# A change to a kernel

A Trainium2 kernel in Tile. Each change is traced through the code before it is run; then its result is given, and at the end why.

## The inputs

From the reference program:

~~~python
D_MODEL = 1024
BATCH = 1
SEQ = 2048
DEPTH = 2
N_A = DEPTH // 2
N_B = DEPTH - N_A
PLE_DIM = 256
EPS = 1e-6
ROPE_THETA = 10000.0
A_HEADS = 4
A_DQK = 128
A_DV = 256
A_QK = A_HEADS * A_DQK
A_VW = A_HEADS * A_DV
A_CONV = 4
A_CHUNK = 64
A_COLS = 2 * A_QK + 3 * A_VW + 2 * A_HEADS
B_KV_HEADS = 4
B_HD = 128
DILATED_GROUPS = ((128, 1), (512, 4), (2048, 16))
B_GROUPS = len(DILATED_GROUPS)
B_QW = B_GROUPS * B_KV_HEADS * B_HD
B_VW = B_KV_HEADS * B_HD
B_COLS = B_QW + B_VW
Q_BLOCK = 128
kernel_name = "yoco_mlstm_dilated_swa_ple"
_drawn_inputs = setup_inputs
def setup_inputs(seed: int = 0) -> dict:
    key = jax.random.key(seed)
    ks = jax.random.split(key, 24)
    nrm = jax.random.normal
    f32 = jnp.float32
    x = nrm(ks[0], (BATCH, SEQ, D_MODEL), f32)
    p = nrm(ks[1], (DEPTH, BATCH, SEQ, PLE_DIM), f32)
    norm_a = 1.0 + 0.05 * nrm(ks[2], (N_A, D_MODEL), f32)
    w_in_a = nrm(ks[3], (N_A, D_MODEL, A_COLS), f32) * D_MODEL ** -0.5
    conv_a = nrm(ks[4], (N_A, A_CONV, 2 * A_QK), f32) * A_CONV ** -0.5
    b_i = 0.1 * nrm(ks[5], (N_A, A_HEADS), f32)
    b_f = jnp.linspace(3.0, 6.0, A_HEADS, dtype=f32)[None, :] + 0.1 * nrm(ks[6], (N_A, A_HEADS), f32)
    b_gate_a = jnp.concatenate([b_i, b_f], axis=-1)
    hnorm_a = 1.0 + 0.05 * nrm(ks[7], (N_A, A_VW), f32)
    w_out_a = nrm(ks[8], (N_A, A_VW, D_MODEL), f32) * A_VW ** -0.5
    norm_kv = 1.0 + 0.05 * nrm(ks[9], (D_MODEL,), f32)
    w_kv = nrm(ks[10], (D_MODEL, 2 * B_VW), f32) * D_MODEL ** -0.5
    knorm = 1.0 + 0.05 * nrm(ks[11], (B_HD,), f32)
    norm_b = 1.0 + 0.05 * nrm(ks[12], (N_B, D_MODEL), f32)
    w_in_b = nrm(ks[13], (N_B, D_MODEL, B_COLS), f32) * D_MODEL ** -0.5
    qnorm_b = 1.0 + 0.05 * nrm(ks[14], (N_B, B_HD), f32)
    w_out_b = nrm(ks[15], (N_B, B_VW, D_MODEL), f32) * B_VW ** -0.5
    ple_norm = 1.0 + 0.05 * nrm(ks[16], (DEPTH, D_MODEL), f32)
    w_ple_gate = nrm(ks[17], (DEPTH, D_MODEL, D_MODEL), f32) * D_MODEL ** -0.5
    w_ple = nrm(ks[18], (DEPTH, PLE_DIM, D_MODEL), f32) * PLE_DIM ** -0.5
    return {"x": x, "p": p, "norm_a": norm_a, "w_in_a": w_in_a, "conv_a": conv_a,
            "b_gate_a": b_gate_a, "hnorm_a": hnorm_a, "w_out_a": w_out_a,
            "norm_kv": norm_kv, "w_kv": w_kv, "knorm": knorm,
            "norm_b": norm_b, "w_in_b": w_in_b, "qnorm_b": qnorm_b, "w_out_b": w_out_b,
            "ple_norm": ple_norm, "w_ple_gate": w_ple_gate, "w_ple": w_ple}
def setup_inputs(seed=0):
    import zlib
    import numpy as np
    out = dict(_drawn_inputs(seed))
    spreads = {}
    factors = {'norm_kv': 8.0, 'knorm': 8.0, 'norm_b': 8.0, 'qnorm_b': 8.0, 'ple_norm': 5.356}
    for name, (base, spread) in spreads.items():
        noise = np.random.default_rng([zlib.crc32(name.encode()), seed]).standard_normal(out[name].shape)
        drawn = base * np.exp(spread * noise) if base else spread * noise
        out[name] = __import__('jax').numpy.asarray(drawn.astype(out[name].dtype))
    for name, factor in factors.items():
        out[name] = (out[name] * factor).astype(out[name].dtype)
    return out
~~~

## The kernel

This version passes the check below.

~~~python
from contextlib import ExitStack
import concourse.bass as bass
import concourse.tile as tile
from concourse import bass_utils, mybir
from concourse.masks import make_identity
from concourse._compat import with_exitstack
F32 = mybir.dt.float32
F32R = mybir.dt.float32r
BF16 = mybir.dt.bfloat16
AF = mybir.ActivationFunctionType
ALU = mybir.AluOpType
P = 128
SEQ = 2048
DM = 1024
T = 512
NT = T // P
NG = SEQ // T
KD = DM // P
NH = 4
DV = 256
EPS = 1e-6
ZN = 344
BIG = 1.0e30
PRE = 400
@with_exitstack
def trunk_kernel(ctx: ExitStack, tc: tile.TileContext, I: dict, O: dict, upto: int = 9):
    nc = tc.nc
    out = O["out"]
    const = ctx.enter_context(tc.tile_pool(name="const", bufs=1))
    dram = ctx.enter_context(tc.tile_pool(name="dram", bufs=1, space=bass.MemoryType.DRAM))
    psum = ctx.enter_context(tc.tile_pool(name="psum", bufs=8, space=bass.MemoryType.PSUM))
    wp = ctx.enter_context(tc.tile_pool(name="wp", bufs=1))
    xp = ctx.enter_context(tc.tile_pool(name="xp", bufs=12))
    tm = ctx.enter_context(tc.tile_pool(name="tm", bufs=2))
    sm = ctx.enter_context(tc.tile_pool(name="sm", bufs=2))
    def bank():
        return psum.tile([P, 512], F32, name="bank", tag="bank")
    ident = const.tile([P, P], F32, name="ident")
    make_identity(nc, ident)
    ones = const.tile([P, P], F32, name="ones")
    nc.vector.memset(ones, 1.0)
    mhalf = const.tile([P, 4], F32, name="mhalf")
    nc.vector.memset(mhalf, -0.5)
    gam = const.tile([P, 6, KD], F32, name="gam")
    nc.sync.dma_start(gam, I["gam"])
    G_A, G_H, G_KV, G_B, G_P = 0, 1, 2, 3, 4
    convw = const.tile([P, KD, 4], F32, name="convw")
    nc.sync.dma_start(convw, I["conv"])
    bgate = const.tile([P, 8], F32, name="bgate")
    nc.sync.dma_start(bgate, I["bgate"].broadcast_to([P, 8]))
    qkg = const.tile([P, 2, P], F32, name="qkg")
    nc.sync.dma_start(qkg, I["qkg"].broadcast_to([P, 2 * P]).rearrange("p (a d) -> p a d", a=2))
    masks = const.tile([P, 3, P], F32, name="masks")
    nc.sync.dma_start(masks, I["masks"])
    def scratch(name, shape):
        return O[name] if name in O else dram.tile(shape, F32, name=name)
    h2d = scratch("h2d", [NG, KD, P, T])
    kd = scratch("kd", [SEQ, 512])
    vd = scratch("vd", [SEQ, 512])
    qd = scratch("qd", [SEQ, 1536])
    zd = scratch("zd", [SEQ, 512])
    o1d = scratch("o1d", [SEQ, 520])
    o2d = scratch("o2d", [SEQ, 520])
    rowd = dram.tile([NG * NT, NH, 2, P], F32, name="rowd")
    def split(dst_h, dst_l, src, scale):
        nc.scalar.mul(dst_h, src, scale)
        if isinstance(scale, float) and scale == 1.0:
            nc.vector.tensor_tensor(dst_l, src, dst_h.bitcast(F32), op=ALU.subtract)
        else:
            nc.vector.scalar_tensor_tensor(
                dst_l, src, scale, dst_h.bitcast(F32), op0=ALU.mult, op1=ALU.subtract)
    def raw_piece(src, n):
        raw = wp.tile([P, n], F32, name="wraw", tag="wraw", bufs=5)
        nc.sync.dma_start(raw, src)
        return raw
    side = []
    def pump():
        while side:
            try:
                next(side[0])
                return
            except StopIteration:
                side.pop(0)
    def drain():
        while side:
            pump()
    def weights(src, n, scale):
        raw = raw_piece(src, n)
        wh = wp.tile([P, n], F32R, name="wh", tag="wh", bufs=5)
        wl = wp.tile([P, n], F32R, name="wl", tag="wl", bufs=5)
        split(wh, wl, raw, scale)
        return wh, wl
    def project(src, n, nk, X, feat, scale=None, hooks={}, order=None):
        acc = [bank() for _ in range(NT)]
        order = order or range(nk)
        for step, k in enumerate(order):
            xh, xl = X[k]
            sc = 1.0 if scale is None else scale if isinstance(scale, float) else scale[:, k:k + 1]
            with tc.high_priority(offset=PRE):
                wh, wl = weights(src[k], n, sc)
            for i in range(NT):
                cs = slice(i * P, (i + 1) * P)
                for j, (w, x) in enumerate(((wh, xh), (wl, xh), (wh, xl))):
                    first = step == 0 and j == 0
                    last = step == nk - 1 and j == 2
                    if feat:
                        nc.tensor.matmul(acc[i], w[:, cs], x, start=first, stop=last)
                    else:
                        nc.tensor.matmul(acc[i][:, :n], x[:, cs], w, start=first, stop=last)
            if step in hooks:
                hooks[step]()
            pump()
        return acc
    def new_x():
        return (xp.tile([P, T], F32R, name="xh", tag="xh"), xp.tile([P, T], F32R, name="xl", tag="xl"))
    def transposed(tiles, nk, scale, order=None):
        X = {}
        for k in order or range(nk):
            tp = bank()
            for t in range(NT):
                nc.tensor.transpose(tp[:, t * P:(t + 1) * P], tiles[t][:, k * P:(k + 1) * P], ident)
            X[k] = new_x()
            split(*X[k], tp, scale[:, k:k + 1] if scale is not None else 1.0)
        return X
    def rsqrt(dst, src, mul, n):
        t = sm.tile([P, 4], F32, name="rsq", tag="rsq", bufs=4)
        nc.vector.tensor_scalar(t[:, :n], src, mul, EPS, op0=ALU.mult, op1=ALU.add)
        nc.gpsimd.tensor_tensor(dst, t[:, :n], mhalf[:, :n], op=ALU.pow)
    def sumsq(dst, src):
        jk = sm.tile([P, 512], BF16, name="jk", tag="jk", bufs=1)
        n = src.shape[-1]
        nc.scalar.activation(jk[:, :n], src, AF.Square, accum_out=dst)
    def pj(n=512):
        return sm.tile([P, n], F32, name="pj", tag="pj", bufs=8)
    def squares(acc, k, src):
        if k == 0:
            nc.scalar.activation(acc, src, AF.Square)
        else:
            sq = sm.tile([P, T], F32, name="sq", tag="sq", bufs=2)
            nc.scalar.activation(sq, src, AF.Square)
            nc.gpsimd.tensor_tensor(acc, acc, sq, op=ALU.add)
    def new_acc():
        return sm.tile([P, T], F32, name="acc", tag="acc", bufs=2)
    def token_rstd(acc):
        ps = bank()
        for t in range(NT):
            nc.tensor.matmul(ps[:, t:t + 1], acc[:, t * P:(t + 1) * P], ones[:, 0:1], start=True, stop=True)
        r = sm.tile([P, NT], F32, name="rst", tag="rst", bufs=4)
        rsqrt(r, ps[:, 0:NT], 1.0 / DM, NT)
        return r
    def row_rstd(rst):
        ps = bank()
        for t in range(NT):
            dg = sm.tile([P, P], F32, name="dg", tag="dg", bufs=1)
            nc.vector.tensor_scalar_mul(dg, ident, rst[:, t:t + 1])
            nc.tensor.matmul(ps[:, t * P:(t + 1) * P], ones, dg, start=True, stop=True)
        rb = sm.tile([P, T], F32, name="rb", tag="rb", bufs=1)
        nc.scalar.copy(rb, ps)
        return rb
    def tok(g):
        return slice(g * T, (g + 1) * T)
    def mix_out(src, nk, X, res, l, order=None):
        h = tm.tile([P, KD, T], F32, name="h", tag="v", bufs=1)
        for k in range(KD):
            nc.sync.dma_start(h[:, k], res[k])
        sq = new_acc()
        X2 = []
        for grp in range(2):
            acc = project(src[grp], 512, nk, X, True, order=order)
            for i in range(NT):
                k = grp * NT + i
                nc.vector.tensor_tensor(h[:, k], acc[i], h[:, k], op=ALU.add)
                X2.append(new_x())
                split(*X2[k], h[:, k], gam[:, G_P + l, k:k + 1])
                squares(sq, k, h[:, k])
        return h, X2, sq
    def ple(l, g, h, X, sq, done):
        pT = []
        for k in range(2):
            with tc.high_priority(offset=PRE):
                praw = raw_piece(I["pT"][l, g, k], T)
                pT.append(new_x())
                split(*pT[k], praw, 1.0)
        st = {}
        hooks = {4: lambda: st.update(r=token_rstd(sq)), 6: lambda: st.update(rb=row_rstd(st["r"]))}
        for grp in range(2):
            acc = project(I["w_pg"][l, grp], 512, 8, X, True, hooks=hooks if grp == 0 else {})
            rb = st["rb"]
            ths = []
            for i in range(NT):
                th = pj()
                nc.vector.tensor_tensor(th, acc[i], rb, op=ALU.mult)
                nc.scalar.activation(th, th, AF.Tanh, scale=0.5)
                ths.append(th)
            acc = project(I["w_p"][l, grp], 512, 2, pT, True, 0.5)
            for i in range(NT):
                k = grp * NT + i
                nc.vector.scalar_tensor_tensor(ths[i], ths[i], 1.0, acc[i], op0=ALU.add, op1=ALU.mult)
                nc.vector.tensor_tensor(h[:, k], h[:, k], ths[i], op=ALU.add)
                done(k, h[:, k])
    pa = ExitStack()
    ap = pa.enter_context(tc.tile_pool(name="ap", bufs=1))
    tail = ap.tile([P, KD, 3], F32, name="tail")
    nc.vector.memset(tail, 0.0)
    cstate = ap.tile([P, NH, DV + 1], F32, name="cstate")
    nc.vector.memset(cstate, 0.0)
    mcar = ap.tile([NH, 1], F32, name="mcar")
    nc.vector.memset(mcar, 0.0)
    CQK = 0.25 * P ** -0.5
    def a_in(g):
        X = []
        sq = new_acc()
        for k in range(KD):
            with tc.high_priority(offset=PRE):
                raw = raw_piece(I["xT"][g, k], T)
                X.append(new_x())
                split(*X[k], raw, gam[:, G_A, k:k + 1])
                squares(sq, k, raw)
        st = {}
        hooks = {1: lambda: st.update(r=token_rstd(sq)), 4: lambda: st.update(rb=row_rstd(st["r"]))}
        qk = ap.tile([P, 2 * NH, T], F32, name="qk", tag="qk", bufs=1)
        for s, seg in enumerate(("q", "k")):
            acc = project(I["w_" + seg], 512, 8, X, True, hooks=hooks if s == 0 else {})
            rst, rb = st["r"], st["rb"]
            for i in range(NH):
                ct = s * NH + i
                u = pj(T + 3)
                nc.vector.tensor_copy(u[:, 0:3], tail[:, ct])
                nc.vector.tensor_tensor(u[:, 3:], acc[i], rb, op=ALU.mult)
                nc.vector.tensor_copy(tail[:, ct], u[:, T:])
                cv = pj()
                nc.vector.tensor_scalar_mul(cv, u[:, 0:T], convw[:, ct, 0:1])
                for j in range(1, 4):
                    nc.vector.scalar_tensor_tensor(
                        cv, u[:, j:j + T], convw[:, ct, j:j + 1], cv, op0=ALU.mult, op1=ALU.add)
                nc.scalar.activation(u[:, 0:T], cv, AF.Tanh, scale=0.5)
                nc.vector.scalar_tensor_tensor(qk[:, ct], u[:, 0:T], 1.0, cv, op0=ALU.add, op1=ALU.mult)
        half = sm.tile([P, NT], F32, name="halfa", tag="halfa", bufs=2)
        nc.vector.tensor_scalar_mul(half, rst, 0.5)
        z = ap.tile([P, NT, DM], F32, name="z", tag="z", bufs=1)
        ga = sm.tile([P, NT, 8], F32, name="ga", tag="ga", bufs=2)
        def zproj(grp):
            acc = project(I["w_z"][grp], ZN, 8, X, False)
            w = ZN if grp < 2 else ZN - 8
            c0 = grp * ZN
            for t in range(NT):
                nc.scalar.activation(z[:, t, c0:c0 + w], acc[t][:, :w], AF.Tanh, scale=half[:, t:t + 1])
                nc.vector.scalar_tensor_tensor(
                    z[:, t, c0:c0 + w], z[:, t, c0:c0 + w], 1.0, acc[t][:, :w], op0=ALU.add, op1=ALU.mult)
                if grp == 2:
                    nc.vector.scalar_tensor_tensor(
                        ga[:, t], acc[t][:, w:ZN], rst[:, t:t + 1], bgate, op0=ALU.mult, op1=ALU.add)
        zproj(2)
        log_forget(ga)
        pre = []
        side.extend(mlstm_pre(pre, qk, t, g * NT + t, ga[:, t]) for t in range(NT))
        v = tm.tile([P, NT, NH, DV + 1], F32, name="v", tag="v", bufs=1)
        nc.vector.memset(v[:, :, :, DV:], 1.0)
        for grp in range(2):
            acc = project(I["w_v"][grp], 512, 8, X, False)
            for t in range(NT):
                nc.scalar.mul(v[:, t, 2 * grp:2 * grp + 2, 0:DV],
                              acc[t].rearrange("p (h d) -> p h d", h=2), rst[:, t:t + 1])
        o = ap.tile([P, NT, DM], F32, name="o", tag="qk", bufs=1)
        def seq(hp):
            side.extend(mlstm(pre[t], v[:, t], o[:, t], rst[:, t:t + 1], hp) for t in range(NT))
        for grp in range(2):
            if grp == 1:
                drain()
                seq(0)
            acc = project(I["w_o"][grp], 512, 8, X, False)
            cs = slice(grp * 512, grp * 512 + 512)
            for t in range(NT):
                nc.scalar.activation(o[:, t, cs], acc[t], AF.Tanh, scale=half[:, t:t + 1])
                nc.gpsimd.tensor_scalar_add(o[:, t, cs], o[:, t, cs], 1.0)
        drain()
        seq(1)
        zproj(0)
        drain()
        def times(c0, c1):
            for t in range(NT):
                nc.vector.tensor_tensor(z[:, t, c0:c1], z[:, t, c0:c1], o[:, t, c0:c1], op=ALU.mult)
        times(0, ZN)
        times(2 * ZN, DM)
        zproj(1)
        times(ZN, 2 * ZN)
        return z
    def log_forget(ga):
        f = ga[:, :, 4:8]
        def st(name):
            return sm.tile([P, NT, NH], F32, name=name, tag=name, bufs=1)
        e, s, s2, pl = st("ge"), st("gs"), st("gs2"), st("gp")
        nc.vector.scalar_tensor_tensor(e, f, -1.0, f, op0=ALU.mult, op1=ALU.max)
        nc.scalar.activation(e, e, AF.Exp, scale=-1.0)
        nc.vector.tensor_scalar_add(s, e, 2.0)
        nc.vector.reciprocal(s, s)
        nc.vector.tensor_tensor(s, s, e, op=ALU.mult)
        nc.vector.tensor_tensor(s2, s, s, op=ALU.mult)
        nc.vector.tensor_scalar_mul(pl, s2, 1.0 / 17.0)
        for n in (15, 13, 11, 9, 7, 5, 3):
            nc.vector.scalar_tensor_tensor(pl, pl, 1.0 / n, s2, op0=ALU.add, op1=ALU.mult)
        nc.vector.scalar_tensor_tensor(pl, pl, 1.0, s, op0=ALU.add, op1=ALU.mult)
        nc.vector.tensor_scalar_min(f, f, 0.0)
        nc.vector.scalar_tensor_tensor(f, pl, -2.0, f, op0=ALU.mult, op1=ALU.add)
    def ml():
        return ap.tile([P, NH, P], F32, name="ml", tag="ml", bufs=13)
    def mlstm_pre(pre, qk, t, n, ga):
        ts_ = slice(t * P, (t + 1) * P)
        pg = bank()
        nc.tensor.transpose(pg[0:NH, 0:P], ga[:, 0:4], ident)
        nc.tensor.transpose(pg[0:NH, P:2 * P], ga[:, 4:8], ident)
        def rt(name):
            return ap.tile([NH, P], F32, name=name, tag=name, bufs=1)
        b, a, wr, gr = rt("rb_"), rt("ra_"), rt("rw_"), rt("rg_")
        rows = ap.tile([NH, 2, P], F32, name="rows", tag="rows", bufs=1)
        A, IR = rows[:, 0], rows[:, 1]
        nc.vector.tensor_tensor_scan(b, ones[0:NH], pg[0:NH, P:2 * P], 0.0, op0=ALU.mult, op1=ALU.add)
        nc.vector.tensor_tensor(a, pg[0:NH, 0:P], b, op=ALU.subtract)
        nc.vector.tensor_tensor_scan(A, ones[0:NH], a, mcar, op0=ALU.mult, op1=ALU.max)
        nc.vector.tensor_scalar(IR, A, mcar, None, op0=ALU.subtract)
        nc.scalar.activation(IR, IR, AF.Exp, scale=-1.0)
        nc.sync.dma_start(rowd[n], rows)
        br = ap.tile([P, NH, 2, P], F32, name="br", tag="br", bufs=2)
        nc.sync.dma_start(br.rearrange("p h a s -> p (h a s)"),
                          rowd[n:n + 1].rearrange("n h a s -> n (h a s)").broadcast_to([P, NH * 2 * P]))
        nc.vector.tensor_scalar(wr, a, A[:, P - 1:P], None, op0=ALU.subtract)
        nc.scalar.activation(wr, wr, AF.Exp)
        nc.vector.tensor_tensor(gr, A, b, op=ALU.add)
        nc.vector.tensor_copy(mcar, gr[:, P - 1:P])
        nc.vector.tensor_scalar_max(gr, gr, -88.0)
        nc.scalar.activation(gr, gr, AF.Exp, scale=-1.0)
        yield
        yield
        cp = bank()
        for j, r in enumerate((a, wr, gr)):
            nc.tensor.transpose(cp[:, j * NH:(j + 1) * NH], r, ident[0:NH, 0:NH])
        cols = sm.tile([P, 3, NH], F32, name="cols", tag="cols", bufs=5)
        nc.vector.tensor_copy(cols, cp[:, :3 * NH].rearrange("p (n h) -> p n h", n=3))
        AB, IB = br[:, :, 0], br[:, :, 1]
        kp = bank()
        for h in range(NH):
            nc.tensor.transpose(kp[:, h * P:(h + 1) * P], qk[:, NH + h, ts_], ident)
        kt = ml()
        nc.vector.scalar_tensor_tensor(
            kt, kp.rearrange("p (h s) -> p h s", h=NH), CQK,
            cols[:, 1].unsqueeze(2).broadcast_to([P, NH, P]), op0=ALU.mult, op1=ALU.mult)
        yield
        ed = ml()
        for h in range(NH):
            nc.vector.scalar_tensor_tensor(
                ed[:, h], AB[:, h], cols[:, 0, h:h + 1], masks[:, 2], op0=ALU.subtract, op1=ALU.max)
        nc.scalar.activation(ed, ed, AF.Exp, scale=-1.0)
        qi = ml()
        nc.gpsimd.tensor_tensor(qi, qk[:, 0:NH, ts_], IB, op=ALU.mult)
        dec = sm.tile([P, NH], F32, name="dec", tag="dec", bufs=5)
        nc.gpsimd.tensor_copy(dec, IB[:, :, P - 1])
        sp = bank()
        for h in range(NH):
            nc.tensor.matmul(sp[:, h * P:(h + 1) * P], qk[:, NH + h, ts_], qk[:, h, ts_], start=True, stop=True)
        wt = ml()
        nc.vector.scalar_tensor_tensor(
            wt, sp.rearrange("p (h s) -> p h s", h=NH), CQK, ed, op0=ALU.mult, op1=ALU.mult)
        pre.append((wt, qi, kt, dec, cols))
        yield
    def mlstm(pre, v, o, rst, hp):
        wt, qi, kt, dec, cols = pre
        dn = sm.tile([P, NH], F32, name="dn", tag="dn", bufs=2)
        ss = sm.tile([P, 2], F32, name="ssm", tag="ssm", bufs=2)
        for h in (2 * hp, 2 * hp + 1):
            np_ = bank()
            nc.tensor.matmul(np_[:, :DV + 1], wt[:, h], v[:, h], start=True, stop=False)
            nc.tensor.matmul(np_[:, :DV + 1], qi[:, h], cstate[:, h], start=False, stop=True)
            up = bank()
            nc.tensor.matmul(up[:, :DV + 1], kt[:, h], v[:, h], start=True, stop=True)
            nc.vector.scalar_tensor_tensor(
                cstate[:, h], cstate[:, h], dec[:, h:h + 1], up[:, :DV + 1], op0=ALU.mult, op1=ALU.add)
            nc.scalar.activation(dn[:, h:h + 1], np_[:, DV:DV + 1], AF.Abs)
            nc.vector.tensor_tensor(dn[:, h:h + 1], dn[:, h:h + 1], cols[:, 2, h:h + 1], op=ALU.max)
            nc.vector.reciprocal(dn[:, h:h + 1], dn[:, h:h + 1])
            hc = slice(h * DV, (h + 1) * DV)
            nc.vector.scalar_tensor_tensor(
                o[:, hc], np_[:, 0:DV], dn[:, h:h + 1], o[:, hc], op0=ALU.mult, op1=ALU.mult)
            sumsq(ss[:, h - 2 * hp:h - 2 * hp + 1], o[:, hc])
            yield
        rr = sm.tile([P, 2], F32, name="rr", tag="rr", bufs=4)
        rsqrt(rr, ss, 0.25 / DV, 2)
        nc.vector.tensor_scalar(rr, rr, rst, 0.25, op0=ALU.mult, op1=ALU.mult)
        for h in (2 * hp, 2 * hp + 1):
            hc = slice(h * DV, (h + 1) * DV)
            nc.vector.tensor_scalar(o[:, hc], o[:, hc], rr[:, h - 2 * hp:h - 2 * hp + 1], None, op0=ALU.mult)
    def a_out(g, y):
        order = (0, 1, 6, 7, 2, 3, 4, 5)
        X = transposed([y[:, t] for t in range(NT)], KD, gam[:, G_H], order)
        h, X, sq = mix_out(I["w_out_a"], 8, X, I["xT"][g], 0, order)
        sq2 = new_acc()
        X2 = []
        def done(k, hk):
            X2.append(new_x())
            split(*X2[k], hk, 1.0)
            squares(sq2, k, hk)
            nc.sync.dma_start(h2d[g, k], hk)
        ple(0, g, h, X, sq, done)
        return X2, sq2
    def rope_table(g, t, which):
        n = g * NT + t
        cst = sm.tile([P, P], F32, name="cst", tag="cst", bufs=2)
        nc.sync.dma_start(cst, I["cs"][n * P:(n + 1) * P, :])
        tab = sm.tile([P, 2, 2, 64], F32, name="tab", tag=f"tab{which}", bufs=(2, NT)[which])
        q = qkg[:, which].rearrange("p (a d) -> p a d", a=2)
        c, s = cst[:, 0:64], cst[:, 64:128]
        for a in range(2):
            nc.gpsimd.tensor_tensor(tab[:, 0, a], q[:, a], c, op=ALU.mult)
            nc.gpsimd.tensor_tensor(tab[:, 1, a], q[:, 1 - a], s, op=ALU.mult)
        nc.gpsimd.tensor_scalar_mul(tab[:, 1, 0], tab[:, 1, 0], -1.0)
        return tab
    def b_in(g, X, sq, late=lambda: None):
        def rows(t):
            return slice(g * T + t * P, g * T + (t + 1) * P)
        def normrope(acc, t, which, scale, dst, tab):
            ss = sm.tile([P, NH], F32, name="ssb", tag="ssb", bufs=2)
            for hh in range(NH):
                sumsq(ss[:, hh:hh + 1], acc[:, hh * P:(hh + 1) * P])
            rq = sm.tile([P, NH], F32, name="rq", tag="rq", bufs=2)
            nc.vector.tensor_scalar_mul(ss, ss, r2[:, t:t + 1])
            rsqrt(rq, ss, 1.0 / P, NH)
            nc.vector.tensor_scalar(rq, rq, rst[:, t:t + 1], scale, op0=ALU.mult, op1=ALU.mult)
            qn = pj()
            for hh in range(NH):
                nc.scalar.mul(qn[:, hh * P:(hh + 1) * P], acc[:, hh * P:(hh + 1) * P], rq[:, hh:hh + 1])
            q4 = qn.rearrange("p (h a d) -> p h a d", h=NH, a=2)
            ob, tt = pj(), pj()
            t4 = tt.rearrange("p (h a d) -> p h a d", h=NH, a=2)
            for a in range(2):
                nc.vector.tensor_tensor(
                    t4[:, :, a], q4[:, :, 1 - a], tab[:, 1:2, a].broadcast_to([P, NH, 64]), op=ALU.mult)
            nc.vector.tensor_tensor(
                ob.rearrange("p (h c) -> p h c", h=NH), qn.rearrange("p (h c) -> p h c", h=NH),
                tab[:, 0:1].rearrange("p b a d -> p b (a d)").broadcast_to([P, NH, P]), op=ALU.mult)
            nc.gpsimd.tensor_tensor(ob, ob, tt, op=ALU.add)
            nc.sync.dma_start(dst, ob)
        st = {}
        acc = project(I["w_kv"][0], 512, 8, X, False, gam[:, G_KV], hooks={5: lambda: st.update(r=token_rstd(sq))})
        rst = st["r"]
        half = sm.tile([P, NT], F32, name="halfb", tag="halfb", bufs=2)
        nc.vector.tensor_scalar_mul(half, rst, 0.5)
        r2 = sm.tile([P, NT], F32, name="r2", tag="r2", bufs=2)
        nc.vector.tensor_tensor(r2, rst, rst, op=ALU.mult)
        for t in range(NT):
            normrope(acc[t], t, 0, 1.0, kd[rows(t), :], rope_table(g, t, 0))
        acc = project(I["w_kv"][1], 512, 8, X, False, gam[:, G_KV])
        for t in range(NT):
            b = pj()
            nc.scalar.mul(b, acc[t], rst[:, t:t + 1])
            nc.sync.dma_start(vd[rows(t), :], b)
        tabs = [rope_table(g, t, 1) for t in range(NT)]
        def queries(grp):
            acc = project(I["w_in_b"][grp], 512, 8, X, False, gam[:, G_B])
            for t in range(NT):
                normrope(acc[t], t, 1, P ** -0.5, qd[rows(t), grp * 512:(grp + 1) * 512], tabs[t])
        queries(2)
        late()
        queries(1)
        queries(0)
        acc = project(I["w_in_b"][3], 512, 8, X, False, gam[:, G_B])
        for t in range(NT):
            zr, th = pj(), pj()
            nc.scalar.mul(zr, acc[t], half[:, t:t + 1])
            nc.scalar.activation(th, acc[t], AF.Tanh, scale=half[:, t:t + 1])
            nc.vector.scalar_tensor_tensor(th, th, 1.0, zr, op0=ALU.add, op1=ALU.mult)
            nc.sync.dma_start(zd[rows(t), :], th)
    for g in range(NG - 1):
        b_in(g, *a_out(g, a_in(g)))
    X, sq = a_out(NG - 1, a_in(NG - 1))
    pa.close()
    bp = ctx.enter_context(tc.tile_pool(name="bp", bufs=2))
    def strided(d, r, res, b, c0=0, c1=512):
        return d[b * P * r:(b + 1) * P * r, c0:c1].rearrange("(i r) c -> r i c", r=r)[res]
    def load(d, r, res, b, name, bufs, c0=0):
        t = bp.tile([P, 512], F32, name=name, tag=name, bufs=bufs)
        nc.sync.dma_start(t, strided(d, r, res, b, c0, c0 + 512))
        return t
    def turned(src, name, bufs, copy):
        tp = bank()
        for h in range(NH):
            nc.tensor.transpose(tp[:, h * P:(h + 1) * P], src[:, h * P:(h + 1) * P], ident)
        t = bp.tile([P, 512], F32, name=name, tag=name, bufs=bufs)
        copy(t, tp)
        return t
    def attend(grp, r, res, b, kv, prev, finish):
        kr = load(kd, r, res, b, "kr", 2)
        qr = load(qd, r, res, b, "qr", 2, grp * 512)
        if prev == "load":
            kp = load(kd, r, res, b - 1, "kr", 2)
        yield
        kv["k"] = turned(kr, "kT", 4, nc.scalar.copy)
        qT = turned(qr, "qT", 2, nc.vector.tensor_copy)
        if prev == "load":
            prev = {"k": turned(kp, "kT", 4, nc.scalar.copy), "v": load(vd, r, res, b - 1, "vt", 5)}
        kv["v"] = load(vd, r, res, b, "vt", 5)
        yield
        kvs = ([prev] if prev else []) + [kv]
        nk = len(kvs)
        n = nk * P
        mk = masks[:, 2 - nk:2].rearrange("p a k -> p (a k)")
        md = bp.tile([P, 8], F32, name="md", tag="md", bufs=4)
        nm = bp.tile([P, NH], F32, name="nm", tag="nm", bufs=2)
        prs = []
        for hp in range(2):
            h0 = 2 * hp
            sp = bank()
            for hh in range(2):
                hs = slice((h0 + hh) * P, (h0 + hh + 1) * P)
                for j in range(nk):
                    nc.tensor.matmul(sp[:, hh * n + j * P:hh * n + (j + 1) * P], qT[:, hs], kvs[j]["k"][:, hs],
                                     start=True, stop=True)
            pr = bp.tile([P, 2, 2 * P], F32, name="pr", tag="pr", bufs=4)
            prs.append(pr)
            for hh in range(2):
                h = h0 + hh
                nc.vector.tensor_tensor_reduce(
                    out=pr[:, hh, :n], in0=sp[:, hh * n:(hh + 1) * n], in1=mk,
                    scale=1.0, scalar=-3.0e38, op0=ALU.add, op1=ALU.max, accum_out=md[:, h:h + 1])
            nc.vector.tensor_scalar_mul(nm[:, h0:h0 + 2], md[:, h0:h0 + 2], -1.0)
            for hh in range(2):
                h = h0 + hh
                nc.scalar.activation(pr[:, hh, :n], pr[:, hh, :n], AF.Exp, bias=nm[:, h:h + 1],
                                     accum_out=md[:, 4 + h:5 + h])
        yield
        pTs = []
        for hp in range(2):
            tp = bank()
            for hh in range(2):
                for j in range(nk):
                    nc.tensor.transpose(tp[:, hh * n + j * P:hh * n + (j + 1) * P],
                                        prs[hp][:, hh, j * P:(j + 1) * P], ident)
            pT = bp.tile([P, 512], F32, name="pT", tag="pT", bufs=4)
            pTs.append(pT)
            (nc.scalar.copy if hp else nc.vector.tensor_copy)(pT[:, :2 * n], tp[:, :2 * n])
        yield
        op = bank()
        for h in range(NH):
            hs = slice(h * P, (h + 1) * P)
            c0 = (h % 2) * n
            for j in range(nk):
                nc.tensor.matmul(op[:, hs], pTs[h // 2][:, c0 + j * P:c0 + (j + 1) * P], kvs[j]["v"][:, hs],
                                 start=j == 0, stop=j == nk - 1)
        finish(op, md)
        yield
    def spill(od, r, res, b):
        def go(op, md):
            ot = bp.tile([P, 520], F32, name="ot", tag="ot", bufs=2)
            nc.scalar.copy(ot[:, 0:512], op)
            nc.vector.tensor_copy(ot[:, 512:], md)
            nc.sync.dma_start(strided(od, r, res, b, 0, 520), ot)
        return go
    def combine(n, y):
        rows = slice(n * P, (n + 1) * P)
        def go(op, md):
            oo = bp.tile([P, 2, 520], F32, name="oo", tag="oo", bufs=2)
            nc.sync.dma_start(oo[:, 0], o1d[rows, :])
            nc.sync.dma_start(oo[:, 1], o2d[rows, :])
            zt = bp.tile([P, 512], F32, name="zt", tag="zt", bufs=1)
            nc.sync.dma_start(zt, zd[rows, :])
            mm = bp.tile([P, NH], F32, name="mm", tag="mm", bufs=2)
            nc.vector.tensor_tensor(mm, oo[:, 0, 512:516], oo[:, 1, 512:516], op=ALU.max)
            nc.vector.tensor_tensor(mm, mm, md[:, 0:4], op=ALU.max)
            ee = bp.tile([P, 3, NH], F32, name="ee", tag="ee", bufs=2)
            nc.vector.tensor_tensor(ee[:, 0], md[:, 0:4], mm, op=ALU.subtract)
            nc.vector.tensor_tensor(
                ee[:, 1:3], oo[:, :, 512:516], mm.unsqueeze(1).broadcast_to([P, 2, NH]), op=ALU.subtract)
            nc.scalar.activation(ee, ee, AF.Exp)
            dd = bp.tile([P, 3, NH], F32, name="dd", tag="dd", bufs=2)
            nc.vector.tensor_tensor(dd[:, 0], ee[:, 0], md[:, 4:8], op=ALU.mult)
            nc.vector.tensor_tensor(dd[:, 1:3], ee[:, 1:3], oo[:, :, 516:520], op=ALU.mult)
            nc.vector.tensor_tensor(dd[:, 0], dd[:, 0], dd[:, 1], op=ALU.add)
            nc.vector.tensor_tensor(dd[:, 0], dd[:, 0], dd[:, 2], op=ALU.add)
            nc.vector.reciprocal(dd[:, 0], dd[:, 0])
            nc.vector.tensor_tensor(ee, ee, dd[:, 0:1].broadcast_to([P, 3, NH]), op=ALU.mult)
            for h in range(NH):
                hs = slice(h * P, (h + 1) * P)
                nc.scalar.mul(y[:, hs], op[:, hs], ee[:, 0, h:h + 1])
                for j in range(2):
                    nc.vector.scalar_tensor_tensor(
                        y[:, hs], oo[:, j, hs], ee[:, 1 + j, h:h + 1], y[:, hs], op0=ALU.mult, op1=ALU.add)
            nc.gpsimd.tensor_tensor(y, y, zt, op=ALU.mult)
        return go
    def staged(units):
        live = []
        units = list(units)
        while units or live:
            for u in list(live):
                try:
                    next(u)
                except StopIteration:
                    live.remove(u)
            if units:
                live.append(units.pop(0)())
                next(live[-1])
            yield
    def group1(blocks, kvs):
        return [lambda res=res, b=b: attend(
            1, 4, res, b, kvs.setdefault((res, b), {}),
            None if b == 0 else kvs.get((res, b - 1)) or "load", spill(o1d, 4, res, b))
            for res in range(4) for b in blocks]
    def group2():
        return [lambda res=res: attend(2, 16, res, 0, {}, None, spill(o2d, 16, res, 0)) for res in range(16)]
    near, ys = {}, {}
    def group0(g):
        ys[g] = [bp.tile([P, 512], F32, name="y", tag="y", bufs=6) for _ in range(NT)]
        return [lambda t=t, n=g * NT + t: attend(
            0, 1, 0, n, near.setdefault(n, {}), near.get(n - 1), combine(n, ys[g][t])) for t in range(NT)]
    side.append(staged(group1(range(3), {})))
    b_in(NG - 1, X, sq, lambda: side.append(staged(group2() + group0(0))))
    for g in range(NG):
        drain()
        X = transposed(ys[g], 4, None)
        if g + 1 < NG:
            side.append(staged((group1((3,), {}) if g == 0 else []) + group0(g + 1)))
        h, X, sq = mix_out(I["w_out_b"], 4, X, h2d[g], 1)
        ple(1, g, h, X, sq, lambda k, hk, g=g: nc.sync.dma_start(out[g, k], hk))
def layout(inputs):
    import numpy as np
    f = {k: np.asarray(v) for k, v in inputs.items()}
    d = {}
    x = f["x"].reshape(SEQ, DM)
    d["xT"] = np.ascontiguousarray(
        x.reshape(NG, T, KD, P).transpose(0, 2, 3, 1))
    p = f["p"].reshape(2, NG, T, 2, P)
    d["pT"] = np.ascontiguousarray(p.transpose(0, 1, 3, 4, 2))
    def pieces(w, n):
        k, c = w.shape
        return np.ascontiguousarray(w.reshape(k // P, P, c // n, n).transpose(2, 0, 1, 3))
    wa = f["w_in_a"][0]
    d["w_q"] = pieces(wa[:, 0:512], 512)[0]
    d["w_k"] = pieces(wa[:, 512:1024], 512)[0]
    d["w_v"] = pieces(wa[:, 1024:2048], 512)
    d["w_o"] = pieces(wa[:, 2048:3072], 512)
    d["w_z"] = pieces(wa[:, 3072:4104], ZN)
    d["w_out_a"] = pieces(f["w_out_a"][0], 512)
    d["w_pg"] = np.stack([pieces(f["w_ple_gate"][l], 512) for l in range(2)])
    d["w_p"] = np.stack([pieces(f["w_ple"][l], 512) for l in range(2)])
    d["w_kv"] = pieces(f["w_kv"], 512)
    d["w_in_b"] = pieces(f["w_in_b"][0], 512)
    d["w_out_b"] = pieces(f["w_out_b"][0], 512)
    g = np.stack([f["norm_a"][0], f["hnorm_a"][0], f["norm_kv"], f["norm_b"][0], f["ple_norm"][0], f["ple_norm"][1]])
    d["gam"] = np.ascontiguousarray(g.reshape(6, KD, P).transpose(2, 0, 1))
    d["conv"] = np.ascontiguousarray(f["conv_a"][0].reshape(4, KD, P).transpose(2, 1, 0))
    d["bgate"] = np.ascontiguousarray(f["b_gate_a"][0].reshape(1, 8))
    d["qkg"] = np.concatenate([f["knorm"], f["qnorm_b"][0]]).reshape(1, 2 * P)
    inv = (10000.0 ** (-np.arange(0, P, 2) / P)).astype(np.float32)
    ang = np.arange(SEQ, dtype=np.float32)[:, None] * inv[None, :]
    d["cs"] = np.concatenate([np.cos(ang), np.sin(ang)], axis=1)
    i, j = np.arange(P)[:, None], np.arange(P)[None, :]
    m = np.zeros((P, 3, P), np.float32)
    m[:, 0] = np.where(j >= i, 0.0, -BIG)
    m[:, 1] = np.where(j <= i, 0.0, -BIG)
    m[:, 2] = np.where(i <= j, 0.0, BIG)
    d["masks"] = m
    return d
def kernel(**inputs):
    import concourse.bacc as _bacc
    import concourse.tile as _tile
    from concourse import mybir as _mybir
    from concourse.bass_utils import run_bass_kernel_spmd as _run
    nc = _bacc.Bacc("TRN2", target_bir_lowering=False, num_devices=1)
    d = layout(inputs)
    arrays = {f"in_{k}": v for k, v in d.items()}
    args = {k: nc.dram_tensor(f"in_{k}", v.shape, _mybir.dt.from_np(v.dtype), kind="ExternalInput").ap()
            for k, v in d.items()}
    o = nc.dram_tensor("out_0", (NG, KD, P, T), _mybir.dt.float32, kind="ExternalOutput").ap()
    with _tile.TileContext(nc) as tc:
        trunk_kernel(tc, args, {"out": o})
    r = _run(nc, [arrays], core_ids=[0])
    return r.results[0]["out_0"].transpose(0, 3, 1, 2).reshape(1, SEQ, DM)
~~~

## The check

Each version is built for the chip and then run in the instruction-level simulator with its race detector on. The run must end, and the outputs must be finite and agree with the reference within bounds. A version can fail by a data race, a semaphore race, a deadlock, NaN or inf, wrong values, a read of memory that it has not written, or a refusal by the build. The simulator fills memory that was never written with NaN and refuses most reads of bytes that still belong to an earlier tile. Tile gives a tile its slot at its first write; tiles of one tag take their slots in the order in which the code first writes them, while other ready work may be reordered; a deadlock over slots is found when the kernel is built.

## Change 1, to the kernel above

~~~diff
--- before.py
+++ after.py
@@ -43,15 +43,17 @@
     nc.vector.memset(mhalf, -0.5)
     gam = const.tile([P, 6, KD], F32, name="gam")
     nc.sync.dma_start(gam, I["gam"])
+    ready = {}
+    def constants():
+        nc.sync.dma_start(convw, I["conv"])
+        nc.sync.dma_start(bgate, I["bgate"].broadcast_to([P, 8]))
+        nc.sync.dma_start(qkg, I["qkg"].broadcast_to([P, 2 * P]).rearrange("p (a d) -> p a d", a=2))
+        nc.sync.dma_start(masks, I["masks"])
     G_A, G_H, G_KV, G_B, G_P = 0, 1, 2, 3, 4
     convw = const.tile([P, KD, 4], F32, name="convw")
-    nc.sync.dma_start(convw, I["conv"])
     bgate = const.tile([P, 8], F32, name="bgate")
-    nc.sync.dma_start(bgate, I["bgate"].broadcast_to([P, 8]))
     qkg = const.tile([P, 2, P], F32, name="qkg")
-    nc.sync.dma_start(qkg, I["qkg"].broadcast_to([P, 2 * P]).rearrange("p (a d) -> p a d", a=2))
     masks = const.tile([P, 3, P], F32, name="masks")
-    nc.sync.dma_start(masks, I["masks"])
     def scratch(name, shape):
         return O[name] if name in O else dram.tile(shape, F32, name=name)
     h2d = scratch("h2d", [NG, KD, P, T])
@@ -96,8 +98,11 @@
         for step, k in enumerate(order):
             xh, xl = X[k]
             sc = 1.0 if scale is None else scale if isinstance(scale, float) else scale[:, k:k + 1]
-            with tc.high_priority(offset=PRE):
-                wh, wl = weights(src[k], n, sc)
+            if k in ready:
+                wh, wl = ready.pop(k)
+            else:
+                with tc.high_priority(offset=PRE):
+                    wh, wl = weights(src[k], n, sc)
             for i in range(NT):
                 cs = slice(i * P, (i + 1) * P)
                 for j, (w, x) in enumerate(((wh, xh), (wl, xh), (wh, xl))):
@@ -215,7 +220,11 @@
                 raw = raw_piece(I["xT"][g, k], T)
                 X.append(new_x())
                 split(*X[k], raw, gam[:, G_A, k:k + 1])
+                if g == 0 and k < 4:
+                    ready[k] = weights(I["w_q"][k], 512, 1.0)
                 squares(sq, k, raw)
+        if g == 0:
+            constants()
         st = {}
         hooks = {1: lambda: st.update(r=token_rstd(sq)), 4: lambda: st.update(rb=row_rstd(st["r"]))}
         qk = ap.tile([P, 2 * NH, T], F32, name="qk", tag="qk", bufs=1)
@@ -229,8 +238,11 @@
                 nc.vector.tensor_tensor(u[:, 3:], acc[i], rb, op=ALU.mult)
                 nc.vector.tensor_copy(tail[:, ct], u[:, T:])
                 cv = pj()
-                nc.vector.tensor_scalar_mul(cv, u[:, 0:T], convw[:, ct, 0:1])
-                for j in range(1, 4):
+                c1 = pj()
+                nc.scalar.mul(cv, u[:, 0:T], convw[:, ct, 0:1])
+                nc.gpsimd.tensor_scalar_mul(c1, u[:, 1:1 + T], convw[:, ct, 1:2])
+                nc.gpsimd.tensor_tensor(cv, cv, c1, op=ALU.add)
+                for j in range(2, 4):
                     nc.vector.scalar_tensor_tensor(
                         cv, u[:, j:j + T], convw[:, ct, j:j + 1], cv, op0=ALU.mult, op1=ALU.add)
                 nc.scalar.activation(u[:, 0:T], cv, AF.Tanh, scale=0.5)
@@ -253,6 +265,7 @@
         zproj(2)
         log_forget(ga)
         pre = []
+        side.append(iter(range(2)))
         side.extend(mlstm_pre(pre, qk, t, g * NT + t, ga[:, t]) for t in range(NT))
         v = tm.tile([P, NT, NH, DV + 1], F32, name="v", tag="v", bufs=1)
         nc.vector.memset(v[:, :, :, DV:], 1.0)
@@ -320,7 +333,7 @@
         nc.vector.tensor_scalar(IR, A, mcar, None, op0=ALU.subtract)
         nc.scalar.activation(IR, IR, AF.Exp, scale=-1.0)
         nc.sync.dma_start(rowd[n], rows)
-        br = ap.tile([P, NH, 2, P], F32, name="br", tag="br", bufs=2)
+        br = ap.tile([P, NH, 2, P], F32, name="br", tag="br", bufs=1)
         nc.sync.dma_start(br.rearrange("p h a s -> p (h a s)"),
                           rowd[n:n + 1].rearrange("n h a s -> n (h a s)").broadcast_to([P, NH * 2 * P]))
         nc.vector.tensor_scalar(wr, a, A[:, P - 1:P], None, op0=ALU.subtract)
@@ -405,7 +418,7 @@
         n = g * NT + t
         cst = sm.tile([P, P], F32, name="cst", tag="cst", bufs=2)
         nc.sync.dma_start(cst, I["cs"][n * P:(n + 1) * P, :])
-        tab = sm.tile([P, 2, 2, 64], F32, name="tab", tag=f"tab{which}", bufs=(2, NT)[which])
+        tab = sm.tile([P, 2, 2, 64], F32, name="tab", tag=f"tab{which}", bufs=NT)
         q = qkg[:, which].rearrange("p (a d) -> p a d", a=2)
         c, s = cst[:, 0:64], cst[:, 64:128]
         for a in range(2):
@@ -438,6 +451,7 @@
                 tab[:, 0:1].rearrange("p b a d -> p b (a d)").broadcast_to([P, NH, P]), op=ALU.mult)
             nc.gpsimd.tensor_tensor(ob, ob, tt, op=ALU.add)
             nc.sync.dma_start(dst, ob)
+        tabk = [rope_table(g, t, 0) for t in range(NT)]
         st = {}
         acc = project(I["w_kv"][0], 512, 8, X, False, gam[:, G_KV], hooks={5: lambda: st.update(r=token_rstd(sq))})
         rst = st["r"]
@@ -446,7 +460,7 @@
         r2 = sm.tile([P, NT], F32, name="r2", tag="r2", bufs=2)
         nc.vector.tensor_tensor(r2, rst, rst, op=ALU.mult)
         for t in range(NT):
-            normrope(acc[t], t, 0, 1.0, kd[rows(t), :], rope_table(g, t, 0))
+            normrope(acc[t], t, 0, 1.0, kd[rows(t), :], tabk[t])
         acc = project(I["w_kv"][1], 512, 8, X, False, gam[:, G_KV])
         for t in range(NT):
             b = pj()
@@ -583,6 +597,7 @@
                     nc.vector.scalar_tensor_tensor(
                         y[:, hs], oo[:, j, hs], ee[:, 1 + j, h:h + 1], y[:, hs], op0=ALU.mult, op1=ALU.add)
             nc.gpsimd.tensor_tensor(y, y, zt, op=ALU.mult)
+            done0.append(n)
         return go
     def staged(units):
         live = []
@@ -604,18 +619,19 @@
             for res in range(4) for b in blocks]
     def group2():
         return [lambda res=res: attend(2, 16, res, 0, {}, None, spill(o2d, 16, res, 0)) for res in range(16)]
-    near, ys = {}, {}
+    near, ys, done0 = {}, {}, []
     def group0(g):
         ys[g] = [bp.tile([P, 512], F32, name="y", tag="y", bufs=6) for _ in range(NT)]
         return [lambda t=t, n=g * NT + t: attend(
             0, 1, 0, n, near.setdefault(n, {}), near.get(n - 1), combine(n, ys[g][t])) for t in range(NT)]
     side.append(staged(group1(range(3), {})))
-    b_in(NG - 1, X, sq, lambda: side.append(staged(group2() + group0(0))))
+    b_in(NG - 1, X, sq, lambda: side.extend([iter(range(2)), staged(group2() + group0(0) + group1((3,), {}))]))
     for g in range(NG):
-        drain()
+        while len(done0) < (g + 1) * NT:
+            pump()
         X = transposed(ys[g], 4, None)
         if g + 1 < NG:
-            side.append(staged((group1((3,), {}) if g == 0 else []) + group0(g + 1)))
+            side.append(staged(group0(g + 1)))
         h, X, sq = mix_out(I["w_out_b"], 4, X, h2d[g], 1)
         ple(1, g, h, X, sq, lambda k, hk, g=g: nc.sync.dma_start(out[g, k], hk))
 def layout(inputs):
~~~

### Trace

1. Diff order:
 - Loads of `convw`, `bgate`, `qkg`, `masks` move into `constants()`, and a dict `ready` appears.
 - `project` takes weights from `ready` when `k` is in it.
 - `a_in` fills `ready[0..3]` at g=0 (tags wraw, wh, wl), then calls `constants()`.
 - Conv taps 0 and 1 move to ScalarE and GpSimd, with an extra `pj` tile `c1`.
 - A two-step iterator goes ahead of `mlstm_pre`.
 - Tag br goes from 2 slots to 1.
 - Tag tab0 goes from 2 slots to NT=4.
 - `tabk` is built before the first `w_kv` projection.
 - `combine` appends to `done0`.
 - `group1((3,))` moves behind `group0(0)`, and the drain becomes a count on `done0`.

2. Constants: do any readers come before the writes? `constants()` is called in `a_in(0)` right after the X loop. The first reader of `convw` is the conv after project "q"; `bgate` is read in `zproj(2)`, `masks` in `mlstm_pre`, `qkg` in `rope_table`. Each is traced after the call. The names resolve, since the closure runs after the `const.tile` lines. `gam` is still loaded at the top.

3. `ready`: keys 0..3 hold `w_q[0..3]`, n=512, scale 1.0. The first `project` after that is seg "q" with `scale=None`, hence sc=1.0 and the same values. `ready.pop(k)` empties the dict at steps 0..3, so "k" and later projections find nothing. Four of 5 wh/wl slots are held, and the fifth serves k=4. In wraw the order is x0,w0,x1,w1; x raw k is held across w raw k, at most 2 per trip against 5 slots. The readers (splits and squares) need no later wraw tile, so no slot cycle forms.

4. Conv: `nc.scalar.mul(cv, u[:, 0:T], convw[:, ct, 0:1])` has a [P,1] scale, all in SBUF. GpSimd reads `u[:, 1:1 + T]`, columns 1..512 of 515, also SBUF, so its lack of PSUM access does not matter. The add into `cv` and the taps 2, 3 give the same sum up to rounding. Three `pj` tiles per trip against 8 slots; u and cv of trip i finish without any tile of trip i+1. Tanh overwrites u after all three engines read it, an order Tile tracks by tile access.

5. Iterator: `next` gives 0, then 1, then StopIteration, which pops and goes on in the same pump. The four generators need 4 pumps each, so 18 in all. Pumps up to the first write of `o` (which reuses slot qk): 8+8 for v and 8 for `w_o[0]`, 24. All qk reads are emitted by pump 18, before that write.

6. br with 1 slot: is br(t+1) written while br(t) still has readers to come? `pump` runs only `side[0]`. Generator t emits ed, qi and dec (the last uses of AB, IB) in its fourth pump; generator t+1 starts in the next. The `dec` copy means that `mlstm` never reads br. One slot costs overlap only.

7. tab0 with 4 slots: `tabk` holds 4 tables until the four `normrope` calls; 4 slots cover them, and cst rotates on 2. What does the growth do to space? Each table is 256 fp32 = 1024 B, so +2048 B in `sm`. `sm` lives to the end of the kernel, whereas the 4096 B saved in br belong to `ap`, which `pa.close()` drops before `bp` opens. Both phases need a byte sum, with slots padded to 32 B.

8. Shared pools, per partition:
 - const: 512+512+32+192+128+32+1024+1536 = 3968.
 - wp: 15×2048 = 30720.
 - xp: 24×2048 = 49152.
 - tm: tag v, max(16384, 4·4·257·4=16448) = 16448.
 - sm: rsq 128, jk 1024, pj 8×2080=16640, sq 4096, acc 4096, rst 128, dg 512, rb 2048, halfa 64, ga 256, ge/gs/gs2/gp 256, cols 320, dec 160, dn 64, ssm 64, rr 128, cst 1024, tab0 4096, tab1 4096, ssb/rq/halfb/r2 256; total 39456.
 - Sum: 139744 (137696 before the change).

9. Phase A, `ap`: tail 96, cstate 4128, mcar 32, qk 16384, z 16384, ml 13×2048=26624, four row tiles 2048, rows 1024, br 4096; total 70816. With the shared pools: 210560. Before the change it was 137696+74912 = 212608. The Trainium skill's SBUF page gives 224 KiB less 16 KiB of DMA scratch, about 208 KiB, which is 212992 B. Both figures fit, the old one by 384 B.

10. Phase B, `bp`: kr 2, qr 2, kT 4, qT 2, vt 5 make 15×2048=30720; md 128, nm 64; pr 4×2048=8192; pT 8192; ot 2×2080=4160; oo 2×4160=8320; zt 2048; mm 64; ee 128; dd 128; y 6×2048=12288; total 74432. Before: 137696+74432 = 212128, which fits by 864 B. After: 139744+74432 = 214176, which is 1184 B over 212992. Could padding account for it? Unpadded, pj shrinks by 160 B and the small tiles by a few hundred more: rsq, rst, halfa, dec, dn, ssm, rr and the like give about 16 to 24 B per slot over some 40 slots, under 1 KB with cols, ee, mm and nm. The stated 32-byte padding applies, and the padded sum stands. Nothing in the diff shrinks `bp`, `xp`, `wp` or `const`.

11. Remaining: group order. After `late()`, 24 pumps remain in `b_in`: 2 idle, 16 starts for group2, 4 for group0(0), so group1(3) starts at pump 23. Its `qd` columns 512:1024 were written by `queries(1)` after pump 8. Its `o1d` rows 1536.. are read only by `combine` for n≥12, in a later `staged` that starts once this one ends.

12. `while len(done0) < (g + 1) * NT`: each group0(g) is already in `side`, so its four combines raise the count to 4, 8, 12, 16 and the Python loop ends. y: 4 tiles of g are read by `transposed` before the g+1 combines need slots 7 and 8. near[3] holds one kT and one vt across group1(3), as the old order did; the older units' reads need no newer slot.

13. Weighing: dataflow, order and operands close everywhere else. The space sum of step 10 fails on every schedule, since pool sizes are fixed when the kernel is built: the two tab0 slots were paid for in a pool that phase B no longer has. The doubt is in the exact limit and padding, a margin of 1184 B. Forecast: the build should refuse the kernel when `bp` is placed, for lack of SBUF.

Verdict before the run: the build refuses it (chance of passing: 17 in 100).

### Result

The version was refused by the build.

~~~text
ValueError: Not enough space for pool "bp" with 72.6875 kb per partition, max_allocated=0 in MemoryType.SB. There was 71.375 kb per partition left
  Pool allocated at kernel.py:489
  line 688, in kernel: trunk_kernel(tc, args, {"out": o})
~~~

## Trying a fix

Step 10 found it: its 74432 B for `bp` are the message's 72.6875 kb; the 71.375 kb left are 73088 B, so 1344 B are missing. Raising `tab0` to NT slots added 2048 B to `sm`. Tables of both kinds are never needed together, so one tag can serve both.

~~~diff
--- before.py
+++ after.py
@@ -419,5 +419,5 @@
         cst = sm.tile([P, P], F32, name="cst", tag="cst", bufs=2)
         nc.sync.dma_start(cst, I["cs"][n * P:(n + 1) * P, :])
-        tab = sm.tile([P, 2, 2, 64], F32, name="tab", tag=f"tab{which}", bufs=NT)
+        tab = sm.tile([P, 2, 2, 64], F32, name="tab", tag="tab", bufs=NT)
         q = qkg[:, which].rearrange("p (a d) -> p a d", a=2)
         c, s = cst[:, 0:64], cst[:, 64:128]
~~~

Four shared slots free 4096 B, so `bp` should see 77184 B left against 74432 B. The new risk is a slot cycle: `tabs` now waits for the four key `normrope` calls, and the next `tabk` for the previous queries. Both sets of readers are traced before the new writes and need no newer table, so none forms. What remains is a fault in the reordered groups that the refusal hid. Chance of passing: 86 in 100.

The patched version passed the check.

The run confirms that the shortage was the fault and that one `tab` tag causes no deadlock or race in the check; the version was not run on a chip. The patch cures the fault and keeps the early `tabk`. It gives up overlap: `tabs` can no longer be built while the key tables hold the four slots. Taking `pT` from 4 slots to 3 would free 2048 B in `bp`; no run tested that.

## Why change 1 failed

The rule comes from the message: a pool must fit in what the open pools leave per partition, and `sm` stays open to the end. Before the change, `(2, NT)[which]` gave `tab0` two slots; 75136 B would then have been left for `bp`, which fits by 704 B. That margin protected the kernel.

On a chip. The build refuses this version, so no program exists and nothing reaches a chip.

The trace in hindsight. The forecast was right. Step 10 decided it.

The limit in step 9, set against the sum of step 8, left slightly too much room: "about 208 KiB, which is 212992 B". The bytes that the message leaves, plus the trace's 139744 B of shared pools, give 212832 B, 160 B less; the printed lines do not show where those bytes go. Hence step 10's "1184 B over" is 1344 B, and its old margin "fits by 864 B" is 704 B. Step 9's "the old one by 384 B" is 224 B.

The result settles the doubt over limit and padding. The patched version keeps the reordered groups, the single `br` slot and the `ready` weights, and its pass supports steps 2 to 6, 11 and 12.

To carry over. When a change adds slots to a pool that stays open and removes them from one that closes, sum each phase separately, in padded bytes: a saving in a closed pool does nothing for a pool opened after it.
